# A change to a kernel

A Trainium2 kernel in raw Bass. Each change is traced through the code before it is run; then its result is given, and at the end why.

## The inputs

From the reference program:

~~~python
D_MODEL = 1024
BATCH = 1
SEQ = 256
DEPTH = 2
DEC_BATCH = 1
DEC_SEQ = 256
PAST_LEN = 128
N_EVEN = (DEPTH + 1) // 2
N_ODD = DEPTH // 2
EPS = 1e-6
SSD_HEADS = 16
SSD_HEAD_DIM = 64
SSD_INNER = SSD_HEADS * SSD_HEAD_DIM
SSD_GROUPS = 2
SSD_HPG = SSD_HEADS // SSD_GROUPS
SSD_STATE = 128
SSD_CONV = 3
SSD_CHUNK = 128
SSD_CONV_DIM = SSD_INNER + 2 * SSD_GROUPS * SSD_STATE
MLA_HEADS = 8
MLA_Q_LORA = 256
MLA_KV_LORA = 128
MLA_NOPE = 128
MLA_ROPE = 64
MLA_V = 128
MLA_QBLOCK = 128
ROPE_THETA = 10000.0
EVEN_IN = SSD_INNER + SSD_CONV_DIM + 2 * SSD_HEADS + MLA_Q_LORA + MLA_KV_LORA + MLA_ROPE
EVEN_MIX = SSD_INNER + MLA_HEADS * MLA_V
GLA_HEADS = 4
GLA_KEY = D_MODEL // 2
GLA_VAL = D_MODEL
GLA_HK = GLA_KEY // GLA_HEADS
GLA_HV = GLA_VAL // GLA_HEADS
GLA_GATE_RANK = 16
GLA_GATE_NORM = 16.0
GLA_CHUNK = 64
ODD_IN = 2 * GLA_KEY + 2 * GLA_VAL + 2 * GLA_GATE_RANK
D_FF = 2816
FFN_CONV = 3
kernel_name = 'hybrid_ssd_mla_gla_encoder'
~~~

The reference program's inputs, by name, type and shape:

~~~text
x_prompt: float32 [1, 256, 1024]
x_sample: float32 [1, 256, 1024]
hyb_w_in: float32 [1, 1024, 3040]
ssd_conv_w: float32 [1, 3, 1536]
ssd_conv_b: float32 [1, 1536]
ssd_a_log: float32 [1, 2, 16]
ssd_dt_bias: float32 [1, 2, 16]
ssd_d: float32 [1, 16]
ssd_norm_w: float32 [1, 1024]
mla_q_norm_w: float32 [1, 256]
mla_w_qb: float32 [1, 256, 1536]
mla_kv_norm_w: float32 [1, 128]
mla_w_kvb: float32 [1, 128, 2048]
hyb_w_out: float32 [1, 2048, 1024]
gla_w_in: float32 [1, 1024, 3104]
gla_w_gk2: float32 [1, 2, 16, 512]
gla_b_gk: float32 [1, 2, 512]
gla_norm_w: float32 [1, 256]
gla_w_out: float32 [1, 1024, 1024]
ffn_w_in: float32 [2, 1024, 5632]
ffn_conv_w: float32 [2, 3, 5632]
ffn_conv_b: float32 [2, 5632]
ffn_w_out: float32 [2, 2816, 1024]
norm_w: float32 [2, 4, 1024]
~~~

## The kernel

This version passes the check below. Parts that the changes do not touch are left out, as marked.

~~~python
from contextlib import ExitStack
import concourse.bass as bass
import numpy as np
from concourse import mybir
F32, F32R = mybir.dt.float32, mybir.dt.float32r
ACT, ALU, AX = mybir.ActivationFunctionType, mybir.AluOpType, mybir.AxisListType
P = 128
D = 1024
KD = D // P
SEQ, NREQ = 256, 2
T = SEQ * NREQ
NBLK = T // P
EPS = 1e-6
HEADS, HDIM = 16, 64
GHEADS = 8
QLORA, NOPE, ROPE, MHEADS = 256, 128, 64, 8
QSCALE = float(NOPE + ROPE) ** -0.5
GLA_HEADS, CH = 4, 64
NCH = SEQ // CH
# ... lines 20 to 34 stand in the diff
               ("kvn", 1), ("bgk", 8), ("glan", 2), ("fw0", 132), ("fw1", 132), ("fb0", 44), ("fb1", 44), ("eps", 1)]:
    PCOLS[_n] = _at
    _at += _c
NPARAM = _at
CCOLS = {"ident": 0, "maskF": 128, "maskB": 512, "rot": 896, "seldup": 1024, "selrot": 1152}
NCONST = 1280
def build_program(nc, x_in, w_stream, w_gk, params, consts, rope, glac, out):
    ctx = ExitStack()
    with ctx:
        sems = {}
        def sem(name):
            if name not in sems:
                sems[name] = ctx.enter_context(nc.semaphore(name))
            return sems[name]
# ... lines 49 to 57 stand in the diff
        with ExitStack() as s:
            xtok_late = sb("xtok1", NBLK * T, F32, s)
        with ExitStack() as s:
# ... lines 61 to 67 left out
        with ExitStack() as s:
            xw_hi = sb("xw_hi", KD * T, F32R, s)
            xw_lo = sb("xw_lo", KD * T, F32R, s)
        with ExitStack() as s:
            m_ffn = sb("m_ffn", KD * T, F32, s)
# ... lines 73 to 80 left out
        with ExitStack() as s:
# ... lines 82 to 95 left out
            with ExitStack() as q:
                qn_hi = sb("qn_hi", 2 * T, F32R, q)
                qn_lo = sb("qn_lo", 2 * T, F32R, q)
                ckv_hi = sb("ckv_hi", T, F32R, q)
                ckv_lo = sb("ckv_lo", T, F32R, q)
# ... lines 101 to 118 left out
        with ExitStack() as s:
            g_hi = sb("g_hi", FF * T, F32R, s)
            g_lo = sb("g_lo", FF * T, F32R, s)
# ... lines 122 to 142 left out
        bank = [ctx.enter_context(nc.psum_tensor(f"bank{i}", [P, T], F32)) for i in range(8)]
# ... lines 144 to 151 left out
        ADDS = {"res_hi": 8, "res_sq": 8, "res_lo": 8, "res_acc": 7, "res_ss": 1, "res_sd": 1, "res_rstd": 1,
                "res_rstdm": 1, "res_t": 6, "res_x": 6, "res_pool": 4, "out_m": 8, "out_sq": 8, "out_acc": 6, "out_ss": 1,
                "out_sd": 1, "fin_u": 2 * FF, "fin_mid": 2 * FF, "fin_taps": 4 * FF, "fin_gelu": FF,
                "fin_prod": FF, "fin_hi": FF, "fin_lo": FF, "ssd_lo": KD, "gla_lo": KD}
# ... lines 156 to 196 stand in the diff
                last.then_inc(mm, 1)
            return last
# ... lines 199 to 202 left out
        def obank(u):
            return bank[u]
        def pe_out(pe, k, name, per, a_of_block, first_by_chunk=None, between=None):
# ... lines 206 to 223 stand in the diff
            nc.tensor.matmul(bank[7][:], ones[:, 0:P], sqacc[:], start=True, stop=False)
            pe.wait_ge(sem("out_sq"), of("out_sq", k) + KD)
            nc.tensor.matmul(bank[7][:], ones[:, 0:P], cbuf[1][:], start=False, stop=True).then_inc(sem("out_ss"), 1)
        def act_out(act, k, name, per, m_tile):
            base = BASE[name]
            def body(t, ft):
                for u in range(2):
# ... lines 231 to 237 stand in the diff
                    if fc > 2:
                        act.wait_ge(sem("out_acc"), of("out_acc", k) + c - 2)
# ... lines 240 to 246 stand in the diff
            body(1, 1)
            body(2, 2)
            body(3, 3)
            act.wait_ge(sem("out_ss"), of("out_ss", k) + 1)
            nc.scalar.activation(ubuf[0][:], bank[7][:], ACT.Sqrt, bias=prm("eps"),
                                 scale=1.0 / D).then_inc(sem("out_sd"), 1)
        def pool_add_square(pool, k, what, c, fc, u):
            pool.wait_ge(sem(f"{what}_sq"), of(f"{what}_sq", k) + c + 1)
            if fc > 1:
                pool.wait_ge(sem(f"{what}_acc"), of(f"{what}_acc", k) + c - 1)
            nc.gpsimd.tensor_tensor(sqacc[:], sqacc[:], cbuf[u][:], ALU.add).then_inc(sem(f"{what}_acc"), 1)
        def pool_out(pool, k, name, per):
# ... lines 259 to 265 stand in the diff
            if k >= 0:
# ... lines 267 to 270 left out
            def low(c):
                dve.wait_ge(sem("res_hi"), of("res_hi", k) + c + 1)
                nc.vector.scalar_tensor_tensor(out=ck(xw_lo, c), in0=ck(xres, c), scalar=prm("norm", x_norm(k) + c),
                                               in1=ck(xw_hi, c).bitcast(F32), op0=ALU.mult,
                                               op1=ALU.subtract).then_inc(sem("res_lo"), 1)
# ... lines 276 to 302 left out
        def wait_x(engine, k, c):
            if c in pool_chunks(k):
                engine.wait_ge(sem("res_pool"), of("res_pool", k) + 2 * pool_chunks(k).index(c) + 2)
            else:
                engine.wait_ge(sem("res_x"), of("res_x", k) + c + 1 - sum(q < c for q in pool_chunks(k)))
        def act_res(act, k):
            for c in range(KD):
# ... lines 310 to 315 left out
                nc.scalar.activation(ck(xw_hi, c), ck(xres, c), ACT.Copy,
                                     scale=prm("norm", x_norm(k) + c)).then_inc(sem("res_hi"), 1)
                if c > 2:
                    act.wait_ge(sem("res_acc"), of("res_acc", k) + c - 2)
# ... lines 320 to 328 stand in the diff
        def pool_res(pool, k, m_tile):
# ... lines 330 to 342 left out
            for c in range(1, KD):
                if k >= 0 and c in (1, 3):
# ... lines 345 to 359 stand in the diff
                                           scalar=prm(w, of), in1=req(dst[:])[:, :, 1:SEQ], op0=ALU.mult,
                                           op1=ALU.add).then_inc(sem(taps), 1)
            dve.wait_ge(sem(taps), 2 * count + 1)
# ... lines 363 to 365 left out
        def scaled(dve, out_ap, src):
            return nc.vector.tensor_tensor(out_ap, src[:], rstd[:], ALU.mult)
        def fbank(ft, u):
            return bank[u if ft == 0 else 2 + u]
        def pe_fin(pe, l):
            base = BASE[f"fin{l}"]
            r = 2 * l
            def body(t, ft):
                for u in range(2):
# ... lines 375 to 383 stand in the diff
        def act_fin(act, l):
            base = BASE[f"fin{l}"]
# ... lines 386 to 395 stand in the diff
                    nc.scalar.activation(cbuf[u][:], ubuf[u][:], ACT.Identity, bias=prm(f"fb{l}", u * FF + t),
                                         scale=prm(f"fw{l}", 2 * FF + u * FF + t)).then_inc(sem("fin_mid"), 1)
# ... lines 398 to 404 left out
                nc.scalar.activation(ck(g_hi, t), cbuf[3][:], ACT.Copy).then_inc(sem("fin_hi"), 1)
# ... lines 406 to 408 left out
        def dve_fin(dve, l):
            base = BASE[f"fin{l}"]
            def body(t, ft):
                for u in range(2):
                    j = 2 * t + u
                    dve.wait_ge(mm, base + j + 1)
                    if ft >= 1:
                        dve.wait_ge(sem("fin_taps"), of("fin_taps", l) + 2 * j - 2)
                    scaled(dve, ubuf[u][:], fbank(ft, u)).then_inc(sem("fin_u"), 1)
# ... lines 418 to 421 left out
                if ft >= 1:
                    dve.wait_ge(sem("fin_lo"), of("fin_lo", l) + t)
# ... lines 424 to 426 left out
                nc.vector.tensor_tensor(ck(g_lo, t), cbuf[3][:], ck(g_hi, t).bitcast(F32), ALU.subtract).then_inc(
                    sem("fin_lo"), 1)
            body(0, 0)
            turns(dve, 1, FF, body)
        def pool_fin(pool, l):
# ... lines 432 to 443 stand in the diff
            base = BASE["hin"]
            pe.wait_ge(sem("ones_set"), 1)
            def body(t, ft):
                for u in range(2):
# ... lines 448 to 456 stand in the diff
            pe.wait_ge(sem("ident_in"), 16)
# ... lines 458 to 466 left out
                pe_x_turn(pe, t - Z0)
# ... lines 468 to 474 stand in the diff
                    his(t, ft, u)
                    act.wait_ge(sem("hin_u"), 2 * t + u + 1)
                    if fc >= 2:
# ... lines 478 to 482 left out
            def gate(t, ft):
                for u in range(2):
                    his(t, ft, u)
                    act.wait_ge(sem("hin_u"), 2 * t + u + 1)
                    nc.scalar.activation(ck(zbuf, 2 * t + u - 16), ubuf[u][:], ACT.Silu).then_inc(sem("hin_zsilu"), 1)
            his(0, 0, 1)
            act_dt(act)
            his(1, 1, 0)
            his(1, 1, 1)
# ... lines 492 to 500 left out
        def dve_hin(dve):
            base = BASE["hin"]
            for j in range(4):
                dve.wait_ge(mm, base + j + 1)
# ... lines 505 to 509 left out
            def conv(t, ft):
                for u in range(2):
                    c, fc = 2 * t + u - 4, 2 * ft + u - 4
                    dve.wait_ge(mm, base + 2 * t + u + 1)
# ... lines 514 to 522 left out
            for t in range(Z0, 12):
                for u in range(2):
                    dve.wait_ge(mm, base + 2 * t + u + 1)
# ... lines 526 to 533 left out
        def pool_hin(pool):
# ... lines 535 to 543 stand in the diff
            act.wait_ge(sem("hin_u"), 1)
# ... lines 545 to 586 left out
        def pe_dt_turn(pe):
            pe.wait_ge(sem("dt_dve"), 7)
            for b in range(NBLK):
                for w, src in enumerate((dt_f, a_f)):
                    last = nc.tensor.transpose(bank[2][:, b * P + w * 64:b * P + w * 64 + 64],
                                               src[:, b * P:(b + 1) * P], ident[0:64, 0:64])
            last.then_inc(sem("dt_T"), 1)
        def pe_x_turn(pe, i):
# ... lines 595 to 599 left out
            for half in range(2):
                for c in range(4):
                    last = nc.tensor.transpose(bank[4 + half][:, c * P:(c + 1) * P],
                                               ck(xbc, half * 4 + c)[:, i * P:(i + 1) * P], ident[:])
                last.then_inc(sem("xs_T"), 1)
# ... lines 605 to 609 left out
            for s in range(2):
                last = nc.tensor.matmul(bank[6][:, s * SEQ:(s + 1) * SEQ],
                                        ck(xbc, 8 + g)[:, r * SEQ + s * P:r * SEQ + (s + 1) * P],
                                        ck(xbc, 10 + g)[:, r * SEQ:(r + 1) * SEQ], start=True, stop=True)
            last.then_inc(sem("cb_mm"), 1)
# ... lines 615 to 635 left out
        def dve_xdt(dve):
            dve.wait_ge(mm, BASE["hin"] + 24)
# ... lines 638 to 641 left out
        def pool_xdt(pool):
            pool.wait_ge(mm, BASE["hin"] + 24)
# ... lines 644 to 650 left out
        def pool_ssd(pool):
# ... lines 652 to 658 left out
            for n in range(HEADS):
# ... lines 660 to 664 left out
                    xdt_part(nc.gpsimd, n % 2, 1, n // 2).then_inc(sem("xdt_pool"), 1)
# ... lines 666 to 672 stand in the diff
                 for t in (((0, 0, 256, 0), (1, 256, 384, P)), ((0, 0, 128, 0), (1, 128, 384, 0)))]
        def abank(n, d):
            return bank[2 * (1 - n % 2) + d]
        def dve_pick(dve, n, v, first):
            if not first:
# ... lines 678 to 760 left out
        def act_group_deviation(act):
            for g in range(2):
                act.wait_ge(sem("ssd_ss"), g + 1)
                nc.scalar.activation(group_rstd[g][:], bank[6 + g][:], ACT.Sqrt, bias=prm("eps"),
                                     scale=2.0 / D).then_inc(sem("ssd_sd"), 1)
# ... lines 766 to 771 left out
        def act_ssd_high(act, c):
            act.wait_ge(sem("ssd_n"), c + 1)
            nc.scalar.activation(ck(xw_hi, c), ck(zbuf, c), ACT.Copy, scale=prm("ssdn", c)).then_inc(
# ... lines 775 to 780 left out
        def pe_spread(pe, n, first=False):
# ... lines 782 to 793 left out
        def pe_ssd(pe):
            def y(n):
# ... lines 796 to 800 left out
                for r in range(NREQ):
                    parts = ((0, 0, 0, 0, 256), (1, 1, 0, 128, 384), (0, 1, P, 256, 384), (1, 0, 0, 0, 128))
                    for i, (d, s, l0, a, b) in enumerate(parts):
                        at, x_at = (d * 2 + r) * 384, (d * NBLK + 2 * r + s) * D + n * HDIM
                        last = nc.tensor.matmul(bank[4 + c % 2][u * HDIM:(u + 1) * HDIM,
# ... lines 806 to 808 left out
                last.then_inc(sem("y_mm"), 1)
# ... lines 810 to 876 left out
# ... lines 877 to 885 stand in the diff
                    if e >= 2:
                        pe.wait_ge(sem("mla_gen"), 7 * i + e - 1)
# ... lines 888 to 895 stand in the diff
                else:
                    pe.wait_ge(sem("mla_kd"), 2)
                nc.tensor.matmul(bank[4][:], con("rot"), ubuf[0][:], start=True, stop=True).then_inc(sem("mla_g"), 1)
                for e in (5, 6):
                    pe.wait_ge(sem("mla_gen"), 7 * i + e - 1)
                    for h in range(2):
# ... lines 902 to 910 stand in the diff
# ... lines 911 to 914 left out
                for r in range(NREQ):
                    keys = slice(r * SEQ, (r + 1) * SEQ)
                    for qb in range(2):
                        o = bank[2 + r][:, qb * SEQ:(qb + 1) * SEQ]
                        q = slice(r * SEQ + qb * P, r * SEQ + (qb + 1) * P)
                        nc.tensor.matmul(o, qh[u][:, q], kh[u][:, keys], start=True, stop=False)
                        last = nc.tensor.matmul(o, qr[:, q], kre[u][:, keys], start=False, stop=True)
                    last.then_inc(sem("mla_s"), 1)
            def values(n):
# ... lines 924 to 926 left out
                for r in range(NREQ):
                    if n:
                        pe.wait_ge(sem("mla_pT_dve" if r else "mla_pT_act"), n)
                    for kb in range(2):
                        for qb in range(2):
                            at = (2 * r + qb) * SEQ + kb * P
                            last = nc.tensor.transpose(bank[4 + r][:, kb * SEQ + qb * P:kb * SEQ + (qb + 1) * P],
                                                       prob[u][:, at:at + P], ident[:])
                    last.then_inc(sem("mla_T"), 1)
                if n >= 2:
                    pe.wait_ge(sem("mla_olo"), n - 1)
                for r in range(NREQ):
                    pe.wait_ge(sem("mla_pT_dve" if r else "mla_pT_act"), n + 1)
                    for kb in range(2):
                        at = (2 * r + kb) * 2 * P + u * P
                        last = nc.tensor.matmul(bank[6 + u][:, r * SEQ:(r + 1) * SEQ], vp[i % 2][:, at:at + P],
                                                probT[:, r * T + kb * SEQ:r * T + (kb + 1) * SEQ],
                                                start=kb == 0, stop=kb == 1)
                last.then_inc(sem("mla_o"), 1)
# ... lines 946 to 959 left out
        def act_mla(act):
            base = BASE["mla"]
            def gen(i):
                for e, dst in ((0, qh[0]), (1, qh[1]), (3, kh[0]), (4, kh[1]), (5, None), (6, None)):
# ... lines 964 to 970 stand in the diff
                            act.wait_ge(sem("mla_s"), 4 * i)
                        out_ap = dst[:]
                    else:
                        if i >= 2:
# ... lines 975 to 981 stand in the diff
# ... lines 982 to 993 left out
            def outs(n):
# ... lines 995 to 1010 left out
        def dve_mla(dve):
            def gen(i):
                dve.wait_ge(sem("mla_g"), 7 * i + 3)
# ... lines 1014 to 1021 left out
                dve.wait_ge(sem("mla_g"), 7 * i + 6)
# ... lines 1023 to 1048 left out
            def outs(n):
# ... lines 1050 to 1070 left out
            outs(MHEADS - 1)
        def pool_mla(pool):
            pool.wait_ge(sem("ssd_y"), 2 * KD)
            pool.wait_ge(sem("ssd_acc"), group_adds(KD - 1))
            for u in range(2):
# ... lines 1076 to 1096 stand in the diff
                if ft:
# ... lines 1098 to 1104 left out
            for t in range(G0, 12):
# ... lines 1106 to 1112 left out
                for half in range(2):
                    for c in range(4):
                        last = nc.tensor.transpose(bank[2 + half][:, c * P:(c + 1) * P],
                                                   ck(gqkv, 8 + half * 4 + c)[:, blk * P:(blk + 1) * P], ident[:])
                    last.then_inc(sem("v_T"), 1)
                block(t, t, 1)
# ... lines 1119 to 1125 stand in the diff
                nc.scalar.activation(cbuf[0][:], bank[4][:], ACT.Abs, bias=prm("bgk", t)).then_inc(sem("gate_act"), 1)
                act.wait_ge(sem("gate_act"), 3 * t + 1)
                nc.scalar.activation(cbuf[0][:], cbuf[0][:], ACT.Exp, scale=-1.0).then_inc(sem("gate_act"), 1)
                act.wait_ge(sem("gate_act"), 3 * t + 2)
# ... lines 1130 to 1136 stand in the diff
            act.dma_start(tri[:], glac[:, T + CH:T + CH + 2 * P]).then_inc(sem("tri_in"), 16)
# ... lines 1138 to 1141 left out
            act_gate_exps(act, 1)
# ... lines 1143 to 1149 stand in the diff
                        act.wait_ge(sem("v_T"), 2 * (t - G0) + 1)
                        nc.scalar.activation(vtok[:, (t - G0) * D:(t - G0) * D + T], bank[2][:], ACT.Copy).then_inc(
# ... lines 1152 to 1155 left out
        def dve_carries(dve):
            chunks = gl[:].rearrange("p (d i c x) -> p d i c x", d=2, i=GLA_HEADS * NREQ, c=NCH)
            pairs = carry[:].rearrange("p (d i j) -> p d i j", d=2, j=8)
            for d in range(2):
                own, other = (6, 7) if d == 0 else (7, 6)
                c, x = (2, CH - 1) if d == 0 else (1, 0)
                nc.vector.memset(pairs[:, d, :, own:own + 1], 0.0).then_inc(sem("carry_set"), 1)
                nc.vector.tensor_copy(pairs[:, d, :, other:other + 1], chunks[:, d, :, c, x:x + 1]).then_inc(
                    sem("carry_set"), 2)
            for i, (src, j) in enumerate(((0, 0), (1, 2), (2, 5))):
                for d in range(2):
                    c, x = (src, CH - 1) if d == 0 else (3 - src, 0)
                    at = j if d == 0 else (0, 1, 3)[i]
                    nc.vector.tensor_copy(pairs[:, d, :, at:at + 1], chunks[:, d, :, c, x:x + 1]).then_inc(
# ... lines 1170 to 1181 left out
        def dve_gin(dve):
# ... lines 1183 to 1185 left out
            def part(d):
                def body(t, ft):
                    for u in range(2):
                        dve.wait_ge(mm, base + 2 * t + u + 2)
                        scaled(dve, ck(gqkv, 2 * t + u), gbank(ft, u)).then_inc(sem("gin_u"), 1)
# ... lines 1191 to 1210 left out
            dve.wait_ge(mm, base + 1)
# ... lines 1212 to 1221 left out
            for t in range(G0, 12):
                for u in range(2):
                    dve.wait_ge(mm, base + 2 * t + u + 2)
                    if t > G0:
                        dve.wait_ge(sem("gin_silu"), 2 * (t - G0) + u - 1)
                    scaled(dve, ubuf[u][:], gbank(t, u)).then_inc(sem("gin_u"), 1)
                    if u == 0:
                        dve.wait_ge(sem("v_T"), 2 * (t - G0) + 2)
                        nc.vector.tensor_copy(vtok[:, (t - G0) * D + T:(t - G0 + 1) * D], bank[3][:]).then_inc(
                            sem("vtok_dve"), 1)
                if t == G0 + 1:
                    dve.wait_ge(sem("gate_w"), G0)
                    dve_zero_keys(dve, 0)
# ... lines 1235 to 1247 stand in the diff
            return {(0, 1): (0, 1, 0), (0, 2): (0, 2, 1), (0, 3): (2, 1, 5),
# ... lines 1249 to 1261 left out
        def dve_keys(dve, n):
# ... lines 1263 to 1271 left out
            if d == 0:
                own = kks(d)[:, :, 0:3 * step].rearrange("p r (c y) -> p r c y", y=step)[:, :, :, 0:CH]
                first, other = 0, 3
            else:
                own = kks(d)[:, :, CH:].rearrange("p r (c y) -> p r c y", y=step)[:, :, :, SEQ:]
                first, other = 1, 0
# ... lines 1278 to 1302 left out
        def pe_gla(pe):
            def scores(n):
# ... lines 1305 to 1314 left out
                for r in range(NREQ):
# ... lines 1316 to 1322 left out
                    last = nc.tensor.matmul(out[:, s * SEQ + (1 - s) * P:s * SEQ + (2 - s) * P],
                                            kks(d)[:, r, c * SEQ + s * P:c * SEQ + (s + 1) * P],
                                            qx[d][:, r * P:(r + 1) * P], start=True, stop=True)
                last.then_inc(sem("gla_s"), 1)
            def values(hd):
                pe.wait_ge(sem("gla_att_f"), 2 * hd + 2)
                pe.wait_ge(sem("gla_att_b"), 2 * hd + 2)
                for w in range(2):
# ... lines 1331 to 1338 left out
                    last.then_inc(sem("gla_o"), 1)
            def sums(hd):
# ... lines 1341 to 1347 left out
                last.then_inc(sem("gla_ss"), 1)
# ... lines 1349 to 1368 left out
        def act_gla(act):
# ... lines 1370 to 1396 left out
            act.wait_ge(mm, BASE["gin"] + 25)
# ... lines 1398 to 1416 left out
        def dve_gla(dve):
            dve.wait_ge(mm, BASE["gin"] + 25)
# ... lines 1419 to 1476 left out
        def pool_gla(pool):
# ... lines 1478 to 1481 left out
            def low(hd):
                for c in (2 * hd, 2 * hd + 1):
# ... lines 1484 to 1486 left out
                    nc.gpsimd.tensor_tensor(ck(xw_lo, c), ck(gg, c), ck(xw_hi, c).bitcast(F32),
# ... lines 1488 to 1496 left out
        def _(sp):
# ... lines 1498 to 1521 stand in the diff
            act_hin(act)
            act_ssd(act)
            act_mla_prep(act)
            act_mla(act)
            act_out(act, 0, "hout", 2, m_hyb)
            act_res(act, 0)
            act_fin(act, 0)
            act_out(act, 1, "fout0", 2, m_ffn)
            act_res(act, 1)
            act_gin(act)
            act_gla(act)
            act_out(act, 2, "gout", 1, m_gla)
            act_res(act, 2)
            act_fin(act, 1)
# ... lines 1536 to 1542 stand in the diff
            pool_ssd(pool)
            pool_mla(pool)
            pool_out(pool, 0, "hout", 2)
            pool_res(pool, 0, m_hyb)
            pool_fin(pool, 0)
            pool_out(pool, 1, "fout0", 2)
            pool_res(pool, 1, m_ffn)
            pool_gin(pool)
            pool_gla(pool)
            pool_out(pool, 2, "gout", 1)
            pool_res(pool, 2, m_gla)
            pool_fin(pool, 1)
            pool_out(pool, 3, "fout1", 2)
            pool_res(pool, 3, m_ffn)
        @block.vector
        def _(dve):
            nc.vector.memset(ones[:], 1.0).then_inc(sem("ones_set"), 1)
# ... lines 1560 to 1573 left out
            dve_res(dve, 3, m_ffn)
        @block.tensor
        def _(pe):
# ... lines 1577 to 1580 left out
            pe_out(pe, 0, "hout", 2,
                   lambda b: (co_hi, co_lo, 0, [("mla_olo", MHEADS)]) if b else (xw_hi, xw_lo, 0, None),
                   first_by_chunk=("ssd_lo", 0), between=last_values)
            pe_fin(pe, 0)
            pe_out(pe, 1, "fout0", 2, ffn_operand(0))
            pe_gin(pe)
            pe_gla(pe)
            pe_out(pe, 2, "gout", 1, lambda b: (xw_hi, xw_lo, 0, None), first_by_chunk=("gla_lo", 0))
            pe_fin(pe, 1)
            pe_out(pe, 3, "fout1", 2, ffn_operand(1))
def _tiles(w, cols):
    kt = w.shape[0] // P
    return w[:, cols].reshape(kt, P, -1, P).transpose(2, 1, 0, 3)
def _by_chunk(v):
    return v.reshape(-1, P).T
def _layout(i):
    a = np.arange
    f32 = np.float32
    sample = {}
    x = np.concatenate([i["x_prompt"][0], i["x_sample"][0]], 0)
    sample["x"] = x.T.reshape(KD, P, T).transpose(1, 0, 2).reshape(P, KD * T)
    dt0, q0, kv0 = 2560, 2592, 2848
    kr0 = kv0 + P
    misc = np.concatenate([dt0 + a(16), kr0 + a(16), dt0 + 16 + a(16), kr0 + a(16), kr0 + a(ROPE)])
# ... lines 1605 to 1630 stand in the diff
    sample["wgk"] = wgk.reshape(P, -1)
    par = np.zeros((P, NPARAM), f32)
# ... lines 1633 to 1637 left out
    for d in range(2):
        rows = slice(32 * d, 32 * d + 16)
        put("dtb", i["ssd_dt_bias"][0].reshape(2, 16, 1)[d], rows)
# ... lines 1641 to 1653 left out
def _constants():
# ... lines 1655 to 1659 left out
    half = n % ROPE
# ... lines 1661 to 1673 left out
def kernel(**inputs):
# ... lines 1675 to 1677 left out
    data = _layout({k: np.asarray(v) for k, v in inputs.items()})
    cst, rope, glac = _constants()
# ... lines 1680 to 1690 left out
~~~

## The check

Each version is built for the chip and then run in the instruction-level simulator with its race detector on. The run must end, and the outputs must be finite and agree with the reference within bounds. A version can fail by a data race, a semaphore race, a deadlock, NaN or inf, wrong values, a read of memory that it has not written, or a refusal by the build. The simulator fills memory that was never written with NaN and refuses most reads of bytes that still belong to an earlier tile. The race detector takes semaphore waits and drains, with what follows from them, as order. Queue order serves between TensorE's matmuls and transposes, except in the row-tile case below; on another engine it does not order a compute instruction's write after an earlier compute instruction's read, whatever the distance. It also counts as data races, when nothing orders them, two engines on one PSUM bank and 32-partition quadrant, reads included; two matmuls from different row tiles of one tiling mode into one bank and quadrant; and two Pool instructions in which different Q7 cores both read or both write the same 16 partitions, the cores being counted from each operand's start partition. A wait on an engine's compute instruction covers its earlier compute instructions. Most reads of SBUF or PSUM bytes last written under another tensor's name are refused, padding included.

## Change 1, to the kernel above

~~~diff
--- before.py
+++ after.py
@@ -20,15 +20,17 @@
 GK_NORM = 1.0 / 16.0
 QG = float(P) ** -0.5
 FF = 2816 // P
-STREAM = [("hin", 24, KD), ("mla", 4, 10), ("hout", 16, KD), ("fin0", 2 * FF, KD), ("fout0", 16, FF // 2),
-          ("gin", 25, KD), ("gout", 8, KD), ("fin1", 2 * FF, KD), ("fout1", 16, FF // 2)]
-BASE, _at = {}, 0
+FOUT_PARTS = (8, 7, 7)
+STREAM = [("hin", 24, (KD,)), ("mla", 8, (6, 4)), ("hout", 16, (KD,)), ("fin0", 2 * FF, (KD,)), ("fout0", 24, FOUT_PARTS),
+          ("gin", 25, (KD,)), ("gout", 8, (KD,)), ("fin1", 2 * FF, (KD,)), ("fout1", 24, FOUT_PARTS)]
+BASE, BLOCKS, _at = {}, [], 0
 for _n, _c, _k in STREAM:
     BASE[_n] = _at
     _at += _c
+    BLOCKS += [(_n, _u // len(_k), sum(_k[:_u % len(_k)]), _k[_u % len(_k)]) for _u in range(_c)]
 TOTAL = _at
-KT_OF = [k for _, c, k in STREAM for _ in range(c)]
-KT_MAX = max(KT_OF)
+SLOTS = 4
+AHEAD = SLOTS - 1
 PCOLS = {}
 _at = 0
 for _n, _c in [("norm", 64), ("cw", 36), ("cb", 12), ("dtb", 1), ("alog", 1), ("dskip", 8), ("ssdn", 8), ("qn", 2),
@@ -49,9 +51,12 @@
         def sb(name, cols, dtype=F32, stack=ctx, parts=P):
             return stack.enter_context(nc.sbuf_tensor(name, [parts, cols], dtype))
         xres = sb("xres", KD * T)
-        raw = [sb(f"raw{i}", KT_MAX * P) for i in range(2)]
-        whi = [sb(f"whi{i}", KT_MAX * P, F32R) for i in range(2)]
-        wlo = [sb(f"wlo{i}", KT_MAX * P, F32R) for i in range(2)]
+        raw, wlo, whi = [], [], []
+        for i in range(SLOTS):
+            with ExitStack() as s:
+                raw.append(sb(f"raw{i}", KD * P, F32, s))
+            wlo.append(sb(f"wlo{i}", KD * P, F32R))
+            whi.append(sb(f"whi{i}", KD * P, F32R))
         rstd = sb("rstd", T)
         sqacc = sb("sqacc", T)
         ubuf = [sb(f"ubuf{i}", T) for i in range(2)]
@@ -156,41 +161,44 @@
         FROM_START = ("res_hi", "res_sq", "res_lo", "res_acc", "res_ss", "res_sd", "res_rstd")
         def of(name, k):
             return ADDS[name] * (k + 1 if name in FROM_START else k)
-        raw_in = [sem("raw_in0"), sem("raw_in1")]
+        raw_in = [sem(f"raw_in{i}") for i in range(SLOTS)]
         w_hi, w_lo, mm = sem("w_hi"), sem("w_lo"), sem("mm_block")
         def turns(eng, t0, t1, body):
             for t in range(t0, t1):
                 body(t, t)
-        def hi(act, base, j, fj):
-            f = base + fj
+        def load(sp, f):
+            name, u, k0, kts = BLOCKS[f]
+            if f >= SLOTS:
+                sp.wait_ge(mm, f - SLOTS + 1)
+            sp.dma_start(raw[f % SLOTS][:, 0:kts * P], w_stream[name][u][:, k0 * P:(k0 + kts) * P]).then_inc(
+                raw_in[f % SLOTS], 16)
+        def hi(act, f):
             if f >= TOTAL:
                 return
-            s, n = f % 2, KT_OF[f] * P
-            act.wait_ge(raw_in[s], (j - fj) * 8 + (f // 2 + 1) * 16)
-            if f >= 2:
-                act.wait_ge(mm, base + j - 1)
+            s, n = f % SLOTS, BLOCKS[f][3] * P
+            act.wait_ge(raw_in[s], (f // SLOTS + 1) * 16)
             nc.scalar.activation(whi[s][:, 0:n], raw[s][:, 0:n], ACT.Copy).then_inc(w_hi, 1)
-        def lo(pool, base, j, fj):
-            f = base + fj
+        def lo(pool, f):
             if f >= TOTAL:
                 return
-            s, n = f % 2, KT_OF[f] * P
-            pool.wait_ge(w_hi, base + j + 1)
+            s, n = f % SLOTS, BLOCKS[f][3] * P
+            pool.wait_ge(w_hi, f + 1)
             nc.gpsimd.tensor_tensor(wlo[s][:, 0:n], raw[s][:, 0:n], whi[s][:, 0:n].bitcast(F32),
                                     ALU.subtract).then_inc(w_lo, 1)
-        def product(pe, base, j, fj, out_ap, a_hi, a_lo, kts=None, k0=0, w0=0, start=True, stop=True, by_chunk=None,
-                    last_of_block=True, wait=True):
-            f = base + fj
-            s = f % 2
-            kts = KT_OF[f] if kts is None else kts
+        def product(pe, f, out_ap, a_hi, a_lo, kts=None, k0=0, w0=0, start=True, stop=True, by_chunk=None,
+                    last_of_block=True, wait=True, frees_last=False):
+            s = f % SLOTS
+            kts = BLOCKS[f][3] if kts is None else kts
             if wait:
-                pe.wait_ge(w_lo, base + j + 1)
+                pe.wait_ge(w_lo, f + 1)
             for k in range(kts):
                 if by_chunk is not None:
                     pe.wait_ge(sem(by_chunk[0]), of(*by_chunk) + k0 + k + 1)
                 ah, al = ck(a_hi, k0 + k), ck(a_lo, k0 + k)
                 wh, wl = whi[s][:, (w0 + k) * P:(w0 + k + 1) * P], wlo[s][:, (w0 + k) * P:(w0 + k + 1) * P]
-                nc.tensor.matmul(out_ap, wh, ah, start=start and k == 0, stop=False)
+                first = nc.tensor.matmul(out_ap, wh, ah, start=start and k == 0, stop=False)
+                if frees_last and k == 0:
+                    first.then_inc(mm, 1)
                 nc.tensor.matmul(out_ap, wh, al, start=False, stop=False)
                 last = nc.tensor.matmul(out_ap, wl, ah, start=False, stop=stop and k == kts - 1)
             if last_of_block:
@@ -206,18 +214,18 @@
             base = BASE[name]
             def body(t, ft):
                 for u in range(2):
-                    c, fc = 2 * t + u, 2 * ft + u
-                    if fc >= 2:
+                    c = 2 * t + u
+                    if c >= 2:
                         pe.wait_ge(sem("out_m"), of("out_m", k) + c - 1)
                     for b in range(per):
                         src_hi, src_lo, k0, ready = a_of_block(b)
-                        if ready is not None and fc == 0:
+                        if ready is not None and c == 0:
                             for stage, n in ready:
                                 pe.wait_ge(sem(stage), n)
-                        product(pe, base, c * per + b, fc * per + b, obank(u)[:], src_hi, src_lo, k0=k0,
+                        product(pe, base + c * per + b, obank(u)[:], src_hi, src_lo, k0=k0,
                                 start=b == 0, stop=b == per - 1,
-                                by_chunk=first_by_chunk if fc == 0 and b == 0 else None)
-                        if between and fc == 0 and b == 0:
+                                by_chunk=first_by_chunk if c == 0 and b == 0 else None)
+                        if between and c == 0 and b == 0:
                             between()
             turns(pe, 0, KD // 2, body)
             pe.wait_ge(sem("out_acc"), of("out_acc", k) + KD - 2)
@@ -231,7 +239,7 @@
                     c, fc = 2 * t + u, 2 * ft + u
                     last = fc == KD - 1
                     for b in range(per - last):
-                        hi(act, base, c * per + b + 2, fc * per + b + 2)
+                        hi(act, base + c * per + b + AHEAD)
                     if last:
                         nc.scalar.activation(small[:, k + 1:k + 2], prm("eps"), ACT.Sqrt)
                     act.wait_ge(mm, base + (c + 1) * per)
@@ -240,7 +248,7 @@
                     nc.scalar.activation(sqacc[:] if fc == 0 else cbuf[u][:], obank(u)[:],
                                          ACT.Square).then_inc(sem("out_sq"), 1)
                     if last:
-                        hi(act, base, (c + 1) * per + 1, (fc + 1) * per + 1)
+                        hi(act, base + (c + 1) * per - 1 + AHEAD)
                     nc.scalar.activation(ck(m_tile, c), obank(u)[:], ACT.Copy,
                                          scale=prm("norm", m_norm(k) + c)).then_inc(sem("out_m"), 1)
             body(0, 0)
@@ -259,7 +267,7 @@
             base = BASE[name]
             for c in range(KD):
                 for b in range(per):
-                    lo(pool, base, c * per + b + 2, c * per + b + 2)
+                    lo(pool, base + c * per + b + AHEAD)
                 if 0 < c < KD - 1:
                     pool_add_square(pool, k, "out", c, c, c % 2)
         def dve_res(dve, k, m_tile):
@@ -320,9 +328,9 @@
                 nc.scalar.activation(sqacc[:] if c == 0 else cbuf[c % 2][:], ck(xres, c),
                                      ACT.Square).then_inc(sem("res_sq"), 1)
                 if k < 0 and c == 4:
-                    hi(act, 0, 1, 1)
-            base = BASE[{-1: "hin", 0: "fin0", 1: "gin", 2: "fin1"}[k]]
-            hi(act, base, 2, 2)
+                    hi(act, 1)
+            if k < 0:
+                hi(act, 2)
             act.wait_ge(sem("res_ss"), of("res_ss", k) + 1)
             nc.scalar.activation(ubuf[0][:], bank[7][:], ACT.Sqrt, bias=prm("eps"),
                                  scale=1.0 / D).then_inc(sem("res_sd"), 1)
@@ -345,15 +353,17 @@
                     update(pool_chunks(k)[c // 2])
                 pool_add_square(pool, k, "res", c, c, c % 2)
                 if k < 0 and c == 4:
-                    lo(pool, 0, 1, 1)
+                    lo(pool, 1)
+            if k < 0:
+                lo(pool, 2)
         def pe_res(pe, k):
             pe.wait_ge(sem("res_acc"), of("res_acc", k) + KD - 1)
             nc.tensor.matmul(bank[7][:], ones[:, 0:P], sqacc[:], start=True, stop=True).then_inc(sem("res_ss"), 1)
-        def product_and_res(pe, k, base, j, out_ap):
+        def product_and_res(pe, k, f, out_ap):
             half = KD // 2
-            product(pe, base, j, j, out_ap, xw_hi, xw_lo, kts=half, stop=False, last_of_block=False)
+            product(pe, f, out_ap, xw_hi, xw_lo, kts=half, stop=False, last_of_block=False)
             pe_res(pe, k)
-            product(pe, base, j, j, out_ap, xw_hi, xw_lo, kts=half, k0=half, w0=half, start=False, wait=False)
+            product(pe, f, out_ap, xw_hi, xw_lo, kts=half, k0=half, w0=half, start=False, wait=False)
         def dve_taps(dve, src, dst, w, n, of, center, taps, count):
             dve.wait_ge(sem(center), count + 1)
             nc.vector.scalar_tensor_tensor(out=req(dst[:])[:, :, 1:SEQ], in0=req(src[:])[:, :, 0:SEQ - 1],
@@ -375,9 +385,9 @@
                     if ft >= 2:
                         pe.wait_ge(sem("fin_u"), of("fin_u", l) + 2 * t - 1 + u)
                     if ft == 0 and u == 1:
-                        product_and_res(pe, r, base, 1, fbank(ft, u)[:])
+                        product_and_res(pe, r, base + 1, fbank(ft, u)[:])
                     else:
-                        product(pe, base, 2 * t + u, 2 * ft + u, fbank(ft, u)[:], xw_hi, xw_lo,
+                        product(pe, base + 2 * t + u, fbank(ft, u)[:], xw_hi, xw_lo,
                                 by_chunk=("res_lo", r) if ft == 0 else None)
             body(0, 0)
             turns(pe, 1, FF, body)
@@ -386,10 +396,7 @@
             def body(t, ft):
                 for u in range(2):
                     j = 2 * t + u
-                    if ft == 0:
-                        hi(act, base, 3 + u, 3 + u)
-                    elif ft > 1 or u:
-                        hi(act, base, j + 2, 2 * ft + u + 2)
+                    hi(act, base + j + AHEAD)
                     act.wait_ge(sem("fin_u"), of("fin_u", l) + j + 1)
                     if u == 0 and ft >= 1:
                         act.wait_ge(sem("fin_prod"), of("fin_prod", l) + t)
@@ -432,12 +439,11 @@
             base = BASE[f"fin{l}"]
             def body(t, ft):
                 for u in range(2):
-                    lo(pool, base, 2 * t + u + 2, 2 * ft + u + 2)
+                    lo(pool, base + 2 * t + u + AHEAD)
             turns(pool, 0, FF - 1, body)
             body(FF - 1, FF - 1)
         def ffn_operand(l):
-            half = FF // 2
-            return lambda b: (g_hi, g_lo, b * half, [("fin_lo", of("fin_lo", l) + half * (b + 1))])
+            return lambda b: (g_hi, g_lo, sum(FOUT_PARTS[:b]), [("fin_lo", of("fin_lo", l) + sum(FOUT_PARTS[:b + 1]))])
         CONV0, Z0 = 2, 8
         SIDE = 6
         def pe_hin(pe):
@@ -448,9 +454,9 @@
                     if ft >= 2:
                         pe.wait_ge(sem("hin_u"), 2 * t - 1 + u)
                     if ft == 0 and u == 1:
-                        product_and_res(pe, -1, base, 1, bank[5][:])
+                        product_and_res(pe, -1, 1, bank[5][:])
                     else:
-                        product(pe, base, 2 * t + u, 2 * ft + u, bank[u if ft else 4 + u][:], xw_hi, xw_lo,
+                        product(pe, base + 2 * t + u, bank[u if ft else 4 + u][:], xw_hi, xw_lo,
                                 by_chunk=("res_lo", -1) if ft == 0 else None)
             body(0, 0)
             body(1, 1)
@@ -468,7 +474,7 @@
         def act_hin(act):
             base = BASE["hin"]
             def his(t, ft, u):
-                hi(act, base, 2 * t + u + 2, 2 * ft + u + 2)
+                hi(act, base + 2 * t + u + AHEAD)
             def conv(t, ft):
                 for u in range(2):
                     c, fc = 2 * t + u - 4, 2 * ft + u - 4
@@ -535,9 +541,9 @@
             base = BASE["hin"]
             def body(t, ft):
                 for u in range(2):
-                    lo(pool, base, 2 * t + u + 2, 2 * ft + u + 2)
+                    lo(pool, base + 2 * t + u + AHEAD)
             turns(pool, 0, 11, body)
-            lo(pool, base, 24, 24)
+            lo(pool, base + 22 + AHEAD)
         group_rstd = [rstd, sqacc]
         dt_f, dta_f, a_f = (ebuf[0][0:64, i * T:(i + 1) * T] for i in range(3))
         def act_dt(act):
@@ -666,7 +672,7 @@
                 if n % 2 and n >= 7:
                     add_square((n - 7) // 2)
                 if n == HEADS // 2:
-                    lo(pool, BASE["hin"], 25, 25)
+                    lo(pool, BASE["mla"] - 1 + AHEAD)
             for c in range(KD - 3, KD):
                 add_square(c)
         TILES = [[(r, s, a, b, l0) for r in range(NREQ) for s, a, b, l0 in t]
@@ -877,9 +883,9 @@
         def pe_mla(pe):
             base = BASE["mla"]
             def gen(i):
-                s = (base + i) % 2
-                outs = [("q", 0, 0, 2), ("q", 1, 2, 2), ("r", 0, 4, 2), ("k", 0, 6, 1), ("k", 1, 7, 1)]
-                pe.wait_ge(w_lo, base + i + 1)
+                s = (base + 2 * i + 1) % SLOTS
+                outs = [("q", 0, 0, 2), ("q", 1, 2, 2), ("r", 0, 4, 2), ("k", 0, 0, 1), ("k", 1, 1, 1)]
+                pe.wait_ge(w_lo, base + 2 * i + 1)
                 if i == 0:
                     pe.wait_ge(sem("mla_lo"), 3)
                 for e, (kind, u, w0, kts) in enumerate(outs):
@@ -888,8 +894,8 @@
                     elif i:
                         pe.wait_ge(sem("mla_gen"), 7 * i - 1 + e)
                     a_hi, a_lo = (ckv_hi, ckv_lo) if kind == "k" else (qn_hi, qn_lo)
-                    product(pe, base, i, i, bank[e % 2][:], a_hi, a_lo, kts=kts, w0=w0, last_of_block=False,
-                            wait=False).then_inc(sem("mla_g"), 1)
+                    product(pe, base + 2 * i + (kind == "k"), bank[e % 2][:], a_hi, a_lo, kts=kts, w0=w0,
+                            last_of_block=False, wait=e == 3, frees_last=e == 3).then_inc(sem("mla_g"), 1)
                 pe.wait_ge(sem("mla_gen"), 7 * i + 3)
                 if i:
                     pe.wait_ge(sem("mla_pT_act"), 2 * i - 1)
@@ -902,9 +908,9 @@
                         blk = 2 * (e - 5) + h
                         o = bank[e % 2][:, h * 256:(h + 1) * 256]
                         tok = slice(blk * P, (blk + 1) * P)
-                        nc.tensor.matmul(o, ckv_hi[:, tok], whi[s][:, 8 * P:10 * P], start=True, stop=False)
-                        nc.tensor.matmul(o, ckv_lo[:, tok], whi[s][:, 8 * P:10 * P], start=False, stop=False)
-                        last = nc.tensor.matmul(o, ckv_hi[:, tok], wlo[s][:, 8 * P:10 * P], start=False, stop=True)
+                        nc.tensor.matmul(o, ckv_hi[:, tok], whi[s][:, 2 * P:4 * P], start=True, stop=False)
+                        nc.tensor.matmul(o, ckv_lo[:, tok], whi[s][:, 2 * P:4 * P], start=False, stop=False)
+                        last = nc.tensor.matmul(o, ckv_hi[:, tok], wlo[s][:, 2 * P:4 * P], start=False, stop=True)
                     last.then_inc(mm if e == 6 else sem("mla_g"), 1)
             def scores(n):
                 i, u = n // 2, n % 2
@@ -964,7 +970,7 @@
                     if e < 6:
                         act.wait_ge(sem("mla_g"), 7 * i + e + (2 if e == 5 else 1))
                     else:
-                        act.wait_ge(mm, base + i + 1)
+                        act.wait_ge(mm, base + 2 * i + 2)
                     act.wait_ge(sem("mla_gen"), 7 * i + e)
                     if dst is not None:
                         if i and e == 0:
@@ -975,7 +981,8 @@
                             act.wait_ge(sem("mla_o"), 2 * i - 2)
                         out_ap = vp[i % 2][:, (e - 5) * T:(e - 4) * T]
                     nc.scalar.activation(out_ap, bank[e % 2][:], ACT.Copy).then_inc(sem("mla_gen"), 1)
-                hi(act, base, i + 2, i + 2)
+                hi(act, base + 2 * i + AHEAD)
+                hi(act, base + 2 * i + 1 + AHEAD)
             def soft(n):
                 u = n % 2
                 act.wait_ge(sem("mla_nm"), n + 1)
@@ -1076,21 +1083,22 @@
                 nc.gpsimd.memset(kre[u][64 - 64 * u:128 - 64 * u, :], 0.0).then_inc(sem("mla_kz"), 1)
                 pool.wait_ge(sem("mla_kz"), u + 1)
             for i in range(4):
-                lo(pool, BASE["mla"], i + 2, i + 2)
+                lo(pool, BASE["mla"] + 2 * i + AHEAD)
+                lo(pool, BASE["mla"] + 2 * i + 1 + AHEAD)
         G0 = 8
         def gbank(ft, u):
             return bank[1 if ft == 0 and u == 0 else 5 + u]
         def pe_gin(pe):
             base = BASE["gin"]
-            product(pe, base, 0, 0, bank[0][:], xw_hi, xw_lo, by_chunk=("res_lo", 1))
+            product(pe, base, bank[0][:], xw_hi, xw_lo, by_chunk=("res_lo", 1))
             def block(t, ft, u):
                 j = 1 + 2 * t + u
                 if ft + u >= 2:
                     pe.wait_ge(sem("gin_u"), j - 1)
                 if ft + u == 0:
-                    product_and_res(pe, 1, base, 1, gbank(0, 0)[:])
+                    product_and_res(pe, 1, base + 1, gbank(0, 0)[:])
                 else:
-                    product(pe, base, j, 1 + 2 * ft + u, gbank(ft, u)[:], xw_hi, xw_lo)
+                    product(pe, base + j, gbank(ft, u)[:], xw_hi, xw_lo)
             def body(t, ft):
                 block(t, ft, 0)
                 pe.wait_ge(sem("gate_w"), t + 1)
@@ -1119,7 +1127,7 @@
         def act_gin(act):
             base = BASE["gin"]
             def body(t, ft):
-                hi(act, base, 2 * t + 3, 2 * ft + 3)
+                hi(act, base + 2 * t + 1 + AHEAD)
                 act.wait_ge(sem("gate_mm"), t + 1)
                 if ft:
                     act.wait_ge(sem("gate_act"), 3 * t)
@@ -1130,7 +1138,8 @@
                 if ft:
                     act.wait_ge(sem("gate_sub"), t)
                 nc.scalar.activation(cbuf[1][:], cbuf[0][:], ACT.Ln, bias=ones[:, 0:1]).then_inc(sem("gate_act"), 1)
-                hi(act, base, 2 * t + 4, 2 * ft + 4)
+                hi(act, base + 2 * t + 2 + AHEAD)
+            hi(act, base + AHEAD)
             act.wait_ge(sem("out_m"), of("out_m", 1) + KD)
             act.dma_start(wgk[:], w_gk).then_inc(sem("wgk_in"), 16)
             act.dma_start(gmask[:], glac[:, 0:T + CH]).then_inc(sem("gmask_in"), 16)
@@ -1143,7 +1152,7 @@
             for t in range(G0, 12):
                 for u in range(2):
                     j = 1 + 2 * t + u
-                    hi(act, base, j + 2, j + 2)
+                    hi(act, base + j + AHEAD)
                     act.wait_ge(sem("gin_u"), j + 1)
                     nc.scalar.activation(ck(gg, j - 17), ubuf[u][:], ACT.Silu).then_inc(sem("gin_silu"), 1)
                     if u == 0:
@@ -1235,13 +1244,13 @@
                     dve_keys(dve, 0)
         def pool_gin(pool):
             base = BASE["gin"]
-            lo(pool, base, 2, 2)
+            lo(pool, base + AHEAD)
             def body(t, ft):
                 for u in range(2):
-                    lo(pool, base, 2 * t + u + 3, 2 * ft + u + 3)
+                    lo(pool, base + 2 * t + u + 1 + AHEAD)
             turns(pool, 0, 10, body)
             for j in range(21, 25):
-                lo(pool, base, j + 2, j + 2)
+                lo(pool, base + j + AHEAD)
         def kks(d):
             return kk[d][:].rearrange("p (r x) -> p r x", r=NREQ)
         def cross(d, c):
@@ -1498,24 +1507,18 @@
             sp.dma_start(par[:], params).then_inc(sem("par_in"), 16)
             for c in range(KD):
                 if c in (0, 4):
-                    sp.dma_start(raw[c // 4][:, 0:KD * P], w_stream["hin"][c // 4]).then_inc(raw_in[c // 4], 16)
+                    load(sp, c // 4)
                 sp.dma_start(ck(xres, c), x_in[:, c * T:(c + 1) * T]).then_inc(sem(f"x_in{c}"), 16)
             sp.dma_start(ident[:], consts[:, 0:P]).then_inc(sem("ident_in"), 16)
-            g = 0
-            for name, count, kt in STREAM:
-                n = kt * P
-                base = BASE[name]
-                for u in range(0 if g else 2, count):
-                    sp.wait_ge(w_lo, base + u - 1)
-                    sp.dma_start(raw[(base + u) % 2][:, 0:n], w_stream[name][u]).then_inc(raw_in[(base + u) % 2], 16)
-                g += count
+            for f in range(2, TOTAL):
+                load(sp, f)
             for c in (0, 1, 5, 2, 3, 6, 4, 7):
                 wait_x(sp, 3, c)
                 sp.dma_start(out[:, c * T:(c + 1) * T], ck(xres, c)).then_inc(sem("out_stored"), 16)
             sp.wait_ge(sem("out_stored"), KD * 16)
         @block.scalar
         def _(act):
-            hi(act, 0, 0, 0)
+            hi(act, 0)
             act_res(act, -1)
             act.dma_start(cst[:], consts[:, P:NCONST]).then_inc(sem("cst_in"), 16)
             act.dma_start(cosin[:], rope).then_inc(sem("rope_in"), 16)
@@ -1536,7 +1539,7 @@
             act_out(act, 3, "fout1", 2, m_ffn)
         @block.gpsimd
         def _(pool):
-            lo(pool, 0, 0, 0)
+            lo(pool, 0)
             pool_res(pool, -1, None)
             pool_hin(pool)
             pool_xdt(pool)
@@ -1605,26 +1608,25 @@
     cols = np.concatenate([misc, kv0 + a(P), q0 + a(QLORA), 1024 + a(1536), a(1024)])
     sample["hin"] = _tiles(i["hyb_w_in"][0], cols)
     qb, kvb = i["mla_w_qb"][0], i["mla_w_kvb"][0]
-    pairs = []
+    queries, keys = [], []
     for h in range(0, MHEADS, 2):
         q_at, kv_at = h * (NOPE + ROPE), h * 2 * P
         nope = [q_at + a(P), q_at + NOPE + ROPE + a(P)]
         rope = np.concatenate([q_at + NOPE + a(ROPE), q_at + 2 * NOPE + ROPE + a(ROPE)])
-        parts = [_tiles(qb, c)[0] for c in (*nope, rope)]
-        parts += [kvb[:, kv_at + o:kv_at + o + P].reshape(P, 1, P) for o in (0, 2 * P, P, 3 * P)]
-        pairs.append(np.concatenate(parts, 1))
-    sample["mla"] = np.stack(pairs)
+        queries.append(np.concatenate([_tiles(qb, c)[0] for c in (*nope, rope)], 1))
+        keys.append(np.concatenate([kvb[:, kv_at + o:kv_at + o + P].reshape(P, 1, P) for o in (0, 2 * P, P, 3 * P)], 1))
+    sample["mla"] = np.concatenate([np.stack(queries), np.stack(keys)], 2)
     sample["hout"] = _tiles(i["hyb_w_out"][0], a(D)).reshape(KD, P, 2, KD, P).transpose(0, 2, 1, 3, 4)
     for l in range(2):
         inner = np.stack([a(FF * P).reshape(FF, P), FF * P + a(FF * P).reshape(FF, P)], 1).reshape(-1)
         sample[f"fin{l}"] = _tiles(i["ffn_w_in"][l], inner)
-        sample[f"fout{l}"] = _tiles(i["ffn_w_out"][l], a(D)).reshape(KD, P, 2, FF // 2, P).transpose(0, 2, 1, 3, 4)
+        sample[f"fout{l}"] = _tiles(i["ffn_w_out"][l], a(D))
     lr0 = 3072
     lr = np.concatenate([lr0 + a(16), lr0 + a(16), lr0 + 16 + a(16), lr0 + a(16), lr0 + a(32), lr0 + a(32)])
     sample["gin"] = _tiles(i["gla_w_in"][0], np.concatenate([lr, a(2048), 2048 + a(1024)]))
     sample["gout"] = _tiles(i["gla_w_out"][0], a(D))
     for n, c, k in STREAM:
-        sample[n] = np.ascontiguousarray(sample[n]).reshape(c, P, k * P)
+        sample[n] = np.ascontiguousarray(sample[n]).reshape(c // len(k), P, sum(k) * P)
     wgk = np.zeros((P, 2, 4 * P), f32)
     wgk[0:16, 0] = i["gla_w_gk2"][0, 0]
     wgk[32:48, 1] = i["gla_w_gk2"][0, 1]
~~~

### Trace

1. Hunks in order.
- STREAM, BLOCKS: hin 24, mla 8 as (6,4), hout 16, fin 44, fout 24 as (8,7,7), gin 25, gout 8. SLOTS=4, AHEAD=3.
- raw/wlo/whi: four slots each; raw[i] is released before wlo[i] is allocated.
- load/hi/lo/product take one global index f; raw_in has four semaphores; `frees_last` adds an mm increment.
- pe_out, act_out, pool_out: indices `base + c * per + b`, prefetch +AHEAD.
- act_res, pool_res: the prefetch remains only for k<0.
- fin, hin, ssd, gin: the same index shift.
- ffn_operand: three parts. mla: split into a query block and a key block.
- SP: `for f in range(2, TOTAL): load(sp, f)`. Layout of mla and fout changed.

2. Bases. hin 0, mla 24, hout 32, fin0 48, fout0 92, gin 116, gout 141, fin1 149, fout1 193, TOTAL 217.

3. Space: before, six tiles of 11*128*4 = 5632 B gave 33792 B. Now wlo and whi give eight tiles of 4096 B = 32768 B, with raw lying on wlo. The use shrinks.

4. Does the raw/wlo overlay break the rule on names? DMA writes raw[s]; hi reads raw; lo reads raw and writes wlo over the same elements; product reads wlo only over its own kts. The next raw read follows a new DMA of exactly that block's width. lo reads and writes the same partitions element by element, and it waits `w_hi, f + 1`, so hi has read raw by then. The names stay consistent.

5. Is slot reuse ordered? load f waits `mm >= f - 3`, meaning block f-4 is finished by PE. PE had waited w_lo for that block, so both hi and lo are done. The new hi waits raw_in[s] >= (f//4+1)*16, which follows from that DMA, so its whi write comes after the old matmuls although the direct mm wait was removed. Two DMAs never share a raw_in semaphore in flight: the later one's mm wait follows the earlier one's consumption. This matches the Trainium skill's DMA page, which warns about two DMAs in flight on one semaphore.

6. mla, i=0: queries are f=24 (slot 0), keys f=25 (slot 1). PE waits w_lo>=25, then runs e=0,1,2. At e=3, `wait=e == 3` gives w_lo>=26. The first matmul of e=3 increments mm to 25; the query matmuls precede it in the queue, and the Trainium skill's TensorE page says matmuls complete in program order. Slot 0 may then be overwritten, and later products use slot 1. e=6 raises mm to 26, matching act's `base + 2 * i + 2`. mla_g still rises by 7: five products, the rot matmul and e=5. Key columns are k0,k1,v0,v1: w0=0,1 and `2 * P:4 * P` agree with the layout order 0,2P,P,3P. For i=3, mm reaches 32 = BASE hout.

7. Prefetch continuity on Pool: 0, 1, 2, then hin 3..24, `lo(pool, base + 22 + AHEAD)` = 25, ssd 26, mla 27..34, hout 35..50, fin0 51..94. No gap so far. On ACT, mla gives 27..34 and hout 35..49, with the last one `base + 16 - 1 + 3` = 50; fin0 gives 51..94. Part of ACT's hin sequence is in lines left out. In the printed gen(0), hi 27 and 28 come after mm>=26; the load of 28 needs mm>=25, which holds.

8. hout, c=0, b=1: hi(36) needs load 36, so mm>=33, which is block 32 finished. PE can finish 32 without further ACT output for c=0. No cycle here.

9. fout0 is now 24 blocks, three per output column. Which per do the callers pass? The kernel has `act_out(act, 1, "fout0", 2, m_ffn)`, `pool_out(pool, 1, "fout0", 2)` and `pe_out(pe, 1, "fout0", 2, ffn_operand(0))`. No hunk changes these. The hunk at the gpsimd block even shows `act_out(act, 3, "fout1", 2, m_ffn)` as context. Is per recomputed inside? The pe_out body begins with `base = BASE[name]` and loops `for b in range(per)`; act_out waits `mm, base + (c + 1) * per`; pool_out loops `range(per)`. Nothing changes it, so per is 2.

10. Run of fout0. c=0: f=92 (kts 8, k0 0), f=93 (kts 7, k0 8). c=1: f=94, which is really part 2 of column 0, taken with k0=0; f=95 is part 0 of column 1, taken with k0=8. c=7: f=106, 107. The data are mispaired but finite: chunk indices stay at or below 15 of 22, and no access leaves a buffer. f=95 reads chunk 15 while the c=0 wait covers fin_lo for 15 chunks only. Its w_lo wait depends on hi(95), issued after ACT's whole fin0, whose late chunks follow from DVE's earlier fin_lo; that read is ordered.

11. Counters at the end of fout0. PE has done 16 blocks: mm = 108. ACT's hi indices run from 95 to 92+14+0+3=109, then 92+16-1+3=110. w_hi = 111. Pool: the last lo is 92+14+1+3=110, so w_lo = 111. SP: load 111 needs mm>=108 and goes; load 112 needs mm>=109 and stands.

12. The out stage for k=1 runs on out_m, out_sq and out_acc, whose counts are per chunk, so it proceeds. Pool reaches gin. PE enters pe_gin: `product(pe, base, bank[0][:], ...)` with f=116 executes `pe.wait_ge(w_lo, 117)`. w_lo is 111.

13. Can anything raise it? Pool runs `lo(pool, base + AHEAD)` = lo(119), waiting w_hi>=120 with w_hi at 111. ACT stands in `act_res` at `res_ss`, which PE raises only after f=116, in `product_and_res`; hi(119), slot 3, comes after it and would wait raw_in[3] >= (29+1)*16 = 480. Loads 3,7,...,111 on slot 3 are 28, giving 448. Load 119 is behind load 112 on SP, which waits mm>=109. mm rises only by PE, which waits on w_lo. The cycle PE, Pool, ACT, PE is closed and no other printed increment of mm or w_lo exists.

14. Remaining places: fout1 has the same per mismatch but is never reached. The fout layout reshape (8, P, 22*P) and BLOCKS slices at 0, 8, 15 chunks are in bounds. gin's own shift 119, 120, ... would be contiguous only after 24 fout0 blocks.

15. Weighing. The mispaired weights in fout0 would give wrong values, but outputs are compared only if the run ends. The stop at gin occurs on every schedule, since it rests on counts alone. No earlier race shows in the printed lines. The forecast is a deadlock, with PE waiting for w_lo 117 against 111.

Verdict before the run: it deadlocks (chance of passing: 2 in 100).

### Result

The version read memory that it had not written, or went out of bounds.

~~~text
RuntimeError: Attempt to read data for sbuf tensor whi3 (id: 18) accessed memory that's uninitialized
~~~

## Trying a fix

The message reports a read of unwritten `whi3`. Slot 3 is first used by f=3. ACT issues `hi(act, 0)`, then `hi(act, 1)` and `hi(act, 2)` in `act_res`; `act_hin` starts at `his(0, 0, 1)`. The changed line `hi(act, base + 2 * t + u + AHEAD)` turns that call from hi(3) into hi(4), so hi(3) is lost. Pool does issue lo(3); hi(4) brings `w_hi` to 4 and lo(3) reads `whi[3]` unwritten. The repair must issue hi(3) between hi(2) and hi(4); the start of that sequence in `act_hin` keeps count and index equal. The same slip between block lists and callers stands at fout0 and fout1: 24 blocks, but all six calls pass 2 parts (steps 9 to 13), so they need 3.

~~~diff
--- before.py
+++ after.py
@@ -492,4 +492,5 @@
                     act.wait_ge(sem("hin_u"), 2 * t + u + 1)
                     nc.scalar.activation(ck(zbuf, 2 * t + u - 16), ubuf[u][:], ACT.Silu).then_inc(sem("hin_zsilu"), 1)
+            his(0, 0, 0)
             his(0, 0, 1)
             act_dt(act)
@@ -1530,5 +1531,5 @@
             act_res(act, 0)
             act_fin(act, 0)
-            act_out(act, 1, "fout0", 2, m_ffn)
+            act_out(act, 1, "fout0", 3, m_ffn)
             act_res(act, 1)
             act_gin(act)
@@ -1537,5 +1538,5 @@
             act_res(act, 2)
             act_fin(act, 1)
-            act_out(act, 3, "fout1", 2, m_ffn)
+            act_out(act, 3, "fout1", 3, m_ffn)
         @block.gpsimd
         def _(pool):
@@ -1549,5 +1550,5 @@
             pool_res(pool, 0, m_hyb)
             pool_fin(pool, 0)
-            pool_out(pool, 1, "fout0", 2)
+            pool_out(pool, 1, "fout0", 3)
             pool_res(pool, 1, m_ffn)
             pool_gin(pool)
@@ -1556,5 +1557,5 @@
             pool_res(pool, 2, m_gla)
             pool_fin(pool, 1)
-            pool_out(pool, 3, "fout1", 2)
+            pool_out(pool, 3, "fout1", 3)
             pool_res(pool, 3, m_ffn)
         @block.vector
@@ -1586,10 +1587,10 @@
                    first_by_chunk=("ssd_lo", 0), between=last_values)
             pe_fin(pe, 0)
-            pe_out(pe, 1, "fout0", 2, ffn_operand(0))
+            pe_out(pe, 1, "fout0", 3, ffn_operand(0))
             pe_gin(pe)
             pe_gla(pe)
             pe_out(pe, 2, "gout", 1, lambda b: (xw_hi, xw_lo, 0, None), first_by_chunk=("gla_lo", 0))
             pe_fin(pe, 1)
-            pe_out(pe, 3, "fout1", 2, ffn_operand(1))
+            pe_out(pe, 3, "fout1", 3, ffn_operand(1))
 def _tiles(w, cols):
     kt = w.shape[0] // P
~~~

ACT now issues 0 to 4 in order, and hi(3) needs only load 3, which waits on no matmul. With three parts, fout0 ends with hi(118) and lo(118), so gin continues at 119 and PE finds `w_lo` 117. fout1 ends at TOTAL. No tile grows. The remaining risk is in left-out lines of the hin and mla sequences and in the overlay of `raw` and `wlo`, which no run has yet carried to the end. A pass is more likely than not. Chance of passing: 82 in 100.

The patched version passed the check.

The pass confirms the two repairs together: the added `his(0, 0, 0)` and three parts per column in all six fout calls. Neither was run without the other, so the stop at gin traced in steps 12 and 13 was never observed alone, and the patched version was not run on a chip. The patch cures the faults, adds no wait beyond those of the missing blocks, and keeps the four slots, the lookahead of 3 and the split of fout and mla.

## Why change 1 failed

`hi` is selected by block index, but `lo` waits on a count, so the count stands for the index only if ACT skips no block. This comes from the code. Before the change the lookahead was 2, and `hi(act, base, 2, 2)` at the end of `act_res` did the work of `his(0, 0, 0)`.

The second rule is also in the code: each stage must consume as many blocks as `STREAM` gives it, since the next `BASE` starts there. Two parts matched 16 blocks per fout stage before the change.

A chip would be harmed: by the code, block 3's product would use stale slot contents, and `w_hi` would stay one short (not run).

The trace in hindsight. Step 7 went wrong. It said "Part of ACT's hin sequence is in lines left out" and passed on, after recounting only Pool's side from block 0. The start of ACT's side is printed: `his(0, 0, 1)`, `act_dt(act)`, `his(1, 1, 0)`. With the changed `his` these are blocks 4 and 5, while `act_res` ends at `hi(act, 2)`.

Steps 4 and 5 took w_hi >= f + 1 to mean that `hi(f)` ran, which fails for f = 3. Step 11's w_hi of 111 shares the gap and would be 110 at most; already `lo(26)`, which waits w_hi >= 27, would stand, since ACT leaves `act_hin` with w_hi at 26. Its w_lo of 111, used again in steps 12 and 15, would then not be reached, and Pool would stand in `pool_ssd` and not reach gin as step 12 said. Step 15's "No earlier race shows" missed this earlier read, and the forecast of a deadlock named a stage that the run never reached.

The mismatch in parts per column that step 9 found stands in the printed code, far behind hin.

To carry over. When a prefetch distance changes and the consumer waits on a shared count, list every block index the producer issues from the first one, including calls that sit outside its loops, and compare the list with the consumer's.
